# A change to a kernel

A Trainium2 kernel in Tile. Each change is traced through the code before it is run; then its result is given, and at the end why.

## The inputs

From the reference program:

~~~python
D_MODEL = 1024
BATCH = 1
SEQ = 512
DEPTH = 2
N_A_LAYERS = DEPTH // 2
N_B_LAYERS = DEPTH - N_A_LAYERS
N_DENSE_FFN = (DEPTH + 1) // 2
N_MOE_FFN = DEPTH // 2
S5_GROUP = 16
S5_GROUPS = D_MODEL // S5_GROUP
S5_STATE = 64
S5_DT_MIN = 1e-3
S5_DT_MAX = 1e-1
MLA_HEADS = 8
QK_NOPE = 128
QK_ROPE = 64
V_DIM = 128
Q_LORA = 256
KV_LORA = 128
ROPE_THETA = 10000.0
Q_BLOCK = 128
FFN_DIM = 2816
N_EXPERTS = 8
TOP_K = 2
EXPERT_DIM = 3584
ROUTE_BLOCK = 128
ALPHA = (2.0 * DEPTH) ** 0.25
BETA = (8.0 * DEPTH) ** -0.25
LN_EPS = 1e-5
RMS_EPS = 1e-6
kernel_name = 'yoco_s5_mla_moe_deepnorm'
~~~

The reference program's inputs, by name, type and shape:

~~~text
x: float32 [1, 512, 1024]
s5_lam_re: float32 [1, 64, 64]
s5_lam_im: float32 [1, 64, 64]
s5_log_step: float32 [1, 64]
s5_b_re: float32 [1, 64, 64, 16]
s5_b_im: float32 [1, 64, 64, 16]
s5_c_re: float32 [1, 64, 16, 64]
s5_c_im: float32 [1, 64, 16, 64]
s5_d: float32 [1, 1024]
s5_w_glu: float32 [1, 1024, 2048]
mla_q_w_a: float32 [1, 1024, 256]
mla_q_norm: float32 [1, 256]
mla_q_w_b: float32 [1, 256, 1536]
mla_o_w: float32 [1, 1024, 1024]
kv_w_a: float32 [1024, 192]
kv_norm: float32 [128]
kv_w_b: float32 [128, 2048]
ffn_w_in: float32 [1, 1024, 5632]
ffn_w_out: float32 [1, 2816, 1024]
moe_router: float32 [1, 1024, 8]
moe_w_in: float32 [1, 8, 1024, 7168]
moe_w_out: float32 [1, 8, 3584, 1024]
ln_g: float32 [2, 2, 1024]
ln_b: float32 [2, 2, 1024]
~~~

## The kernel

This version passes the check below. Parts that the changes do not touch are left out, as marked.

~~~python
import math
from contextlib import ExitStack
import concourse.bass as bass
import concourse.tile as tile
from concourse import mybir
F = mybir.dt.float32
R = mybir.dt.float32r
H = mybir.dt.float16
I32 = mybir.dt.int32
AF = mybir.ActivationFunctionType
OP = mybir.AluOpType
AX = mybir.AxisListType
D = 1024
KD = 8
SEQ = 512
TT = 4
G, NP, GC = 64, 64, 16
# ... lines 18 to 21 left out
HEADS = 8
NE = 8
ED = 3584
CH = 256
NCH = ED // CH
CAPS = (168, 152, 144, 136, 132, 128, 124, 120)
PLAN = ((4,), (0, 7), (1, 6), (2,), (3,), (5,))
DUE = ((0, 7), (1, 6), (2, 3), (), (5,), ())
RANKS = [r for ph in PLAN for r in ph]
LAST = RANKS[-1]
BASES = {r: sum(CAPS[q] for q in RANKS[:i]) for i, r in enumerate(RANKS)} | {LAST: 0}
SLOTS = sum(CAPS) - CAPS[LAST]
MOE = [(r, c) for ph in PLAN for c in range(NCH) for r in ph]
ALPHA = math.sqrt(2.0)
NEG = -1.0e30
WS = 1024.0
XS = 16.0
HS = 16.0
LNS = 608
# ... lines 41 to 49 left out
class Stream:
# ... lines 51 to 63 left out
    def convert(self, upto, alloc=None, eng=None, scale=None):
        nc = self.k.nc
        eng = eng or nc.vector
# ... lines 67 to 92 left out
class Kernel:
# ... lines 94 to 108 left out
    def consts(self):
# ... lines 110 to 112 left out
        nc.gpsimd.iota(jp, pattern=[[1, 128]], base=0, channel_multiplier=-1)
        self.ident = p.tile([128, 128], F, name="ident")
        nc.vector.tensor_scalar(self.ident, jp, 0.0, None, op0=OP.is_equal)
        self.identr = p.tile([128, 128], R, name="identr")
        nc.vector.tensor_scalar(self.identr, jp, 0.0, None, op0=OP.is_equal)
        self.identh = p.tile([128, 128], H, name="identh")
        nc.vector.tensor_scalar(self.identh, jp, 0.0, None, op0=OP.is_equal)
        self.maskr = p.tile([128, 128], R, name="maskr")
        nc.vector.tensor_scalar(self.maskr, jp, 0.0, NEG, op0=OP.is_gt, op1=OP.mult)
        self.before = p.tile([128, 128], H, name="before")
        nc.vector.tensor_scalar(self.before, jp, 0.0, None, op0=OP.is_gt)
        self.ones = p.tile([128, 128], H, name="ones")
        nc.vector.memset(self.ones, 1.0)
        self.sm = self.pool("small", "left")
    def small(self, shape, name, dtype=F, bufs=4):
        return self.sm.tile(shape, dtype, name=name, tag=name, bufs=bufs)
    def rsqrt(self, vs, mul, add):
        V = self.nc.vector
        n = vs[0].shape[1]
        w = [(v, *(self.small([128, 4], "rs_" + c)[:, :n] for c in "hyt")) for v in vs]
        for v, h, y, t in w:
            V.tensor_scalar(h, v, -0.5 * mul, -0.5 * add, op0=OP.mult, op1=OP.add)
        for v, h, y, t in w:
            V.tensor_scalar(y.bitcast(I32), h.bitcast(I32), -0.5, RSQRT, op0=OP.mult, op1=OP.add)
        for _ in range(3):
# ... lines 138 to 148 left out
    def load_gb(self, layer, which, eng=None):
        g = self.gbp.tile([128, 2, D], F, name="gb", tag="gb", bufs=1)
        for i, n in enumerate(("ln_g", "ln_b")):
            src = self.A[n][layer, which]
            (eng or self.nc.gpsimd).dma_start(g[:, i], bass.AP(tensor=src.tensor, offset=src.offset, ap=[[0, 128], [1, D]]))
        self.gb = g
        self.junk = self.gbp.tile([128, D], mybir.dt.bfloat16, name="junk", tag="junk", bufs=1)
    def ln(self, x, sums):
        m = self.ln_sq(x, sums)
        yield
        self.ln_norm([m])
        yield
        self.ln_gb(x)
        yield
    def ln_sq(self, x, sums):
        nc = self.nc
        V = nc.vector
        nm = self.small([128, 1], "ln_nm")
        if sums.shape[1] == 2:
            V.tensor_scalar(nm, sums[:, 0:1], sums[:, 1:2], -1.0 / D, op0=OP.add, op1=OP.mult)
        else:
            V.tensor_reduce(nm, sums, axis=AX.X, op=OP.add)
            V.tensor_scalar(nm, nm, -1.0 / D, None, op0=OP.mult)
        ss = self.small([128, 1], "ln_ss")
        nc.scalar.activation(self.junk, x, AF.Square, bias=nm, accum_out=ss)
        return x, nm, ss
    def ln_norm(self, ms):
        nc = self.nc
        rs = self.rsqrt([ss for _, _, ss in ms], 1.0 / D, 1e-5)
        nbs = [self.small([128, 1], "ln_nb") for _ in ms]
        for (x, nm, ss), r, nb in zip(ms, rs, nbs):
            nc.vector.tensor_mul(nb, nm, r)
        for (x, nm, ss), r, nb in zip(ms, rs, nbs):
# ... lines 182 to 189 stand in the diff
        return self.ps.tile([128, 512], F, name=name, tag="ps", bufs=8)
    def transpose_tt(self, src, tt):
        nc = self.nc
        for hf in range(2):
            p = self.bank()
            for i in range(4):
                k = hf * 4 + i
                nc.tensor.transpose(p[:, i * 128:(i + 1) * 128], src[:, k * 128:(k + 1) * 128], self.ident)
            pv = p.rearrange("p (k t) -> p k t", k=4)
            hi = self.xh[:, hf * 4:hf * 4 + 4, tt * 128:(tt + 1) * 128]
            nc.scalar.activation(hi, pv, AF.Copy)
            nc.vector.tensor_sub(self.xl[:, hf * 4:hf * 4 + 4, tt * 128:(tt + 1) * 128], pv, hi.bitcast(F))
    def warm(self, n):
        p = self.bank("warm").rearrange("p (a b) -> p a b", a=4)
        for _ in range(n):
            self.nc.tensor.matmul(p, self.identr, self.identr[:, None].to_broadcast([128, 4, 128]), start=True, stop=True)
    def mm3(self, out, lh, ll, rh, rl, first, last, **kw):
        mm = self.nc.tensor.matmul
        mm(out, lh, rh, start=first, stop=False, **kw)
        mm(out, lh, rl, start=False, stop=False, **kw)
        mm(out, ll, rh, start=False, stop=last, **kw)
# ... lines 211 to 215 left out
    def glu_mms(self, acc, tt, kp, w):
        ts = slice(tt * 128, (tt + 1) * 128)
        for j in range(2):
            k = 2 * kp + j
            o = k % 4 * 512
            self.mm3(acc, self.xh[:, k, ts], self.xl[:, k, ts], w[0][:, o:o + 512], w[1][:, o:o + 512], k == 0, k == KD - 1)
    def glu_quarter(self, q, st, before=None):
        acc = [self.bank("glu") for _ in range(TT)]
        for kp in range(4):
# ... lines 225 to 228 left out
            for tt in range(TT):
                self.glu_mms(acc[tt], tt, kp, w)
                if kp == 3:
                    self.glu_evac(q, tt, acc[tt])
    def glu_last(self, st):
        ws = [st.out.pop(i) for i in (6, 7)]
        ln = []
        for tt in range(TT):
            acc = self.bank("glu")
# ... lines 238 to 240 left out
            for kp in range(4):
                self.glu_mms(acc, tt, kp, ws[kp // 2])
            if tt in (1, 2):
                next(ln[tt - 1])
            if tt >= 2:
                self.transpose_tt(self.X[:, tt - 2], tt - 2)
            if tt == 3:
                next(ln[2])
            self.glu_evac(3, tt, acc)
            ln.append(self.ln(self.X[:, tt], self.lsum[:, tt]))
            next(ln[tt])
            if tt < 2:
                next(ln[tt])
        next(ln[2])
        next(ln[3])
        next(ln[3])
        return [st.out.pop(self.c_ffn + i) for i in range(2)]
    def glu_evac(self, q, tt, acc):
# ... lines 259 to 263 left out
        nc.vector.scalar_tensor_tensor(x, x, ALPHA, sg, op0=OP.mult, op1=OP.add, accum_out=self.lsum[:, tt, q:q + 1])
# ... lines 265 to 284 left out
    def ffn_f(self, f, w, t0, t1):
# ... lines 286 to 299 left out
        hh, hl = (h[:, f % 2, t0:t1] for h in self.h[f // 2])
        nc.scalar.activation(hh, sg, AF.Copy)
        nc.vector.tensor_sub(hl, sg, hh.bitcast(F))
    def slot(self, name, dtype=R, low=False):
        shape = [128, 4096 if dtype == H else 2048]
        if low:
            return self.sl.tile(shape, dtype, name=name, tag="s8", bufs=2)
        return self.sp.tile(shape, dtype, name=name, tag="s8", bufs=9)
    def pair(self):
        return self.slot("wh"), self.slot("wl")
    def ffn_out(self, st):
        nchunk = NF // 2
        acc = [[self.bank() for _ in range(2)] for _ in range(TT)]
# ... lines 313 to 319 left out
        for tt in range(TT):
# ... lines 321 to 329 left out
    def residual(self, tt, acc):
        sums = self.small([128, 2], "res_s")
        for hf in range(2):
            x = self.X[:, tt, hf * 512:(hf + 1) * 512]
            self.nc.vector.scalar_tensor_tensor(x, x, ALPHA, acc[hf], op0=OP.mult, op1=OP.add,
                                                accum_out=sums[:, hf:hf + 1])
# ... lines 336 to 367 left out
        self.ch, self.cl = view(self.slot("ch")), view(self.slot("cl"))
# ... lines 369 to 371 left out
    def mla_a(self, tt, wa):
# ... lines 373 to 384 left out
        ss = self.small([128, 2], "ss")
# ... lines 386 to 410 left out
    def mla_rope_q(self, tt, w):
# ... lines 412 to 419 left out
        q4, t2 = (r[:, i * 512:(i + 1) * 512].rearrange("p (h v n) -> p h v n", h=HEADS, v=2) for i in range(2))
# ... lines 421 to 435 left out
        for hf in range(2):
# ... lines 437 to 445 left out
        for tt in range(TT):
# ... lines 447 to 523 left out
    def mla(self, st):
        nc = self.nc
        c0 = self.c_mla
        X = self.X
        ln = []
        for tt, acc in enumerate(self.ffn_out(st)):
# ... lines 530 to 595 left out
        for h in range(HEADS + 1):
            if h == HEADS:
                wq = wk = qk = self.qa = self.ch = self.cl = None
            for qb in range(TT):
                if h:
                    low = self.mla_pt(qb)
# ... lines 602 to 628 left out
        self.lg = None
        for tt in range(TT):
# ... lines 631 to 635 left out
            acc = [self.bank() for _ in range(2)]
            for c in range(4):
                self.out_mms(acc, (self.xh[:, 2 * c:2 * c + 2], self.xl[:, 2 * c:2 * c + 2]), tt, wo[c], c == 0, c == 3)
            ln = self.residual(tt, acc)
            next(ln)
# ... lines 641 to 651 left out
        self.dump("x3", X)
    def route_setup(self):
        nc = self.nc
        self.wr = self.mp.tile([128, KD, NE], F, name="wr")
        nc.sync.dma_start(self.wr, self.A["moe_router"][0].rearrange("(k p) e -> p k e", p=128))
        self.xfh, self.xfl = (self.slot(n, H, low=True).rearrange("p (t d) -> p t d", t=TT) for n in ("xfh", "xfl"))
        self.x3t = self.slot("x3t", F).rearrange("p (b k t) -> p b k t", b=2, k=KD)
    def route_t(self, tt):
        nc = self.nc
        x = self.X[:, tt]
        xt = self.x3t[:, tt % 2]
        for hf in range(2):
            p = self.bank()
            for i in range(4):
                k = hf * 4 + i
                nc.tensor.transpose(p[:, i * 128:(i + 1) * 128], x[:, k * 128:(k + 1) * 128], self.ident)
            pv = p.rearrange("p (k t) -> p k t", k=4)
            if hf:
                nc.scalar.activation(xt[:, 4:8], pv, AF.Copy)
            else:
                nc.vector.tensor_copy(xt[:, 0:4], pv)
    def route_l(self, tt):
        nc = self.nc
        if self.lg is None:
            self.lg = self.bank("lg")
        lg = self.lg
        xt = self.x3t[:, tt % 2]
        for k in range(KD):
            nc.tensor.matmul(lg[:, tt * NE:(tt + 1) * NE], xt[:, k], self.wr[:, k], start=k == 0, stop=k == KD - 1)
    def route_x(self, tt):
        nc = self.nc
        x = self.X[:, tt]
        nc.scalar.activation(self.xfh[:, tt], x, AF.Copy, scale=XS)
        nc.vector.scalar_tensor_tensor(self.xfl[:, tt], x, XS, self.xfh[:, tt], op0=OP.mult, op1=OP.subtract)
    def route(self, lg):
        nc = self.nc
        p = self.rp
        V = nc.vector
        bc = lambda a, s: a.to_broadcast(s)
        self.iof = p.tile([128, 256], F, name="iof")
        nc.gpsimd.iota(self.iof, pattern=[[1, 256]], base=0, channel_multiplier=0,
                       allow_small_or_imprecise_dtypes=True)
        self.capb = p.tile([128, 2, NE], F, name="capb")
        for r in range(NE):
            V.memset(self.capb[:, 0, r:r + 1], float(CAPS[r]))
            V.memset(self.capb[:, 1, r:r + 1], float(BASES[r]))
        s3 = [128, TT, NE]
        def t3(name):
            return p.tile(s3, F, name=name)
        def t2(name, n=TT):
            return p.tile([128, n], F, name=name)
        ev = self.iof[:, :NE]
        em = p.tile([128, NE], F, name="em")
        V.tensor_scalar(em, ev, -64.0, None, op0=OP.add)
# ... lines 706 to 744 stand in the diff
        V.tensor_reduce(rk, gt, axis=AX.X, op=OP.add)
        rh = p.tile(s88, F, name="rh")
        V.tensor_tensor(rh, bc(rk[:, None, :], s88), bc(ev[:, :, None], s88), op=OP.is_equal)
        tmp = p.tile(s88, F, name="tmp88")
        V.tensor_mul(tmp, rh, bc(ev[:, None, :], s88))
        ordf = t2("ordf", NE)
        V.tensor_reduce(ordf, tmp, axis=AX.X, op=OP.add)
# ... lines 752 to 766 stand in the diff
            cr = t2("cr", NE)
            V.tensor_reduce(cr, tmp2, axis=AX.X, op=OP.add)
# ... lines 769 to 780 stand in the diff
            nc.scalar.activation(e, d, AF.Exp)
            g = [t2("g0"), t2("g1")]
# ... lines 783 to 788 stand in the diff
            rf = t2("rf")
            own = t2("own")
            rl = bc(rh[:, LAST, None, :], s3)
            for i in range(2):
                V.tensor_mul(t, oh[i], rl)
                V.tensor_reduce(own, t, axis=AX.X, op=OP.add)
                V.tensor_scalar(own, own, -1.0, 1.0, op0=OP.mult, op1=OP.add)
                gi = t2(f"gi{i}")
                V.tensor_mul(gi, g[i], own)
                self.gate.append(gi)
# ... lines 799 to 804 stand in the diff
            self.G = t3("Gd")
            V.tensor_mul(self.G, oh[0], bc(g[0][:, :, None], s3))
# ... lines 807 to 815 stand in the diff
        sel = self.hp.tile([128, TT, max(CAPS)], H, name="sel", tag="sel", bufs=2)
# ... lines 817 to 822 stand in the diff
        n = min(512 // cap, 4)
        for part, x in enumerate((self.xfh, self.xfl)):
            for k0 in range(0, KD, n):
                k1 = min(k0 + n, KD)
                p = self.gbank()
                for k in range(k0, k1):
                    for tt in range(TT):
                        nc.tensor.matmul(p[:, (k - k0) * cap:(k - k0 + 1) * cap], x[:, tt, k * 128:(k + 1) * 128],
                                         sel[:, tt, :cap], start=tt == 0, stop=tt == TT - 1)
                pv = p[:, :(k1 - k0) * cap].rearrange("p (k s) -> p k s", s=cap)
                if share and (part + k0 // n) % 2:
                    nc.vector.tensor_copy(t[:, part, k0:k1], pv)
                else:
                    nc.scalar.activation(t[:, part, k0:k1], pv, AF.Copy)
                if k1 == KD and part:
# ... lines 838 to 848 stand in the diff
    def moe_load(self, upto):
        nc = self.nc
        wi = self.A["moe_w_in"][0].rearrange("e (k p) (v f) -> p e k v f", p=128, v=2)
        wo = self.A["moe_w_out"][0].rearrange("e (f p) d -> p e f d", p=128)
        while self.nload < min(upto, 3 * NE * NCH):
            i, part = divmod(self.nload, 3)
            r, c = MOE[i]
            e = self.ereg[r]
            t = self.big.tile([128, 2048], F, name="mraw", tag="r8", bufs=6)
            if part < 2:
                nc.sync.dma_start(t.rearrange("p (k f) -> p k f", k=KD),
                                  wi[:, bass.ds(e, 1), :, part, c * CH:(c + 1) * CH].rearrange("p o k f -> p (o k) f"))
            else:
                nc.sync.dma_start(t.rearrange("p (f d) -> p f d", d=D),
                                  wo[:, bass.ds(e, 1), 2 * c:2 * c + 2].rearrange("p o f d -> p (o f) d"))
            self.mraw[i, part] = t
            self.nload += 1
    def moe_conv(self, i, part):
        nc = self.nc
        if i >= NE * NCH:
            return
        raw = self.mraw.pop((i, part))
        if part == 0:
            w = self.wp.tile([128, 2, 2, KD * CH], H, name="wi", tag="wf", bufs=2)
            w = [w[:, 0], w[:, 1]]
            w += [self.op.tile([128, 2 * D], H, name=n, tag=n, bufs=3) for n in ("woh", "wol")]
            self.mw[i] = w
        wih, wil, woh, wol = self.mw[i]
        hi, lo = (wih[:, part], wil[:, part]) if part < 2 else (woh, wol)
        nc.scalar.activation(hi, raw, AF.Copy, scale=WS)
        self.mlo.append((3 * i + part, lo, raw, hi))
    def moe_lo(self):
        if self.mlo:
            n, lo, raw, hi = self.mlo.pop(0)
            self.nc.vector.scalar_tensor_tensor(lo, raw, WS, hi, op0=OP.mult, op1=OP.subtract)
            self.moe_load(n + 7)
    def moe_in(self, i, ft):
        nc = self.nc
        r, c = MOE[i]
        cap = CAPS[r]
        wih, wil = self.mw[i][:2]
        xh, xl = self.xe[r]
        p = self.gbank()
        for v in range(2):
            for k in range(KD):
                s = slice(k * CH + ft * 128, k * CH + (ft + 1) * 128)
                self.mm3(p[:, v * cap:(v + 1) * cap], wih[:, v, s], wil[:, v, s], xh[:, k], xl[:, k],
                         k == 0, k == KD - 1)
        sg = self.hp.tile([128, max(CAPS)], F, name="hs", tag="hs", bufs=3)[:, :cap]
        h = self.hp.tile([128, max(CAPS)], F, name="hf", tag="hf", bufs=3)[:, :cap]
        nc.scalar.activation(sg, p[:, :cap], AF.Silu, scale=1.0 / (WS * XS))
# ... lines 900 to 906 stand in the diff
        r, c = MOE[i]
        cap = CAPS[r]
        woh, wol = self.mw.pop(i)[2:]
        direct = cap <= 128
        if c == 0:
            n = 2 if direct else 3
            self.y[r] = self.py.tile([128, n, 512], F, name=f"y{n}", tag=f"y{n}", bufs=1)
        y = self.y[r]
        for ft in range(2):
            hh, hl = self.mh.pop((i, ft))
            first, last = c == 0 and ft == 0, c == NCH - 1 and ft == 1
            if direct:
                for hf in range(2):
                    s = slice(ft * D + hf * 512, ft * D + (hf + 1) * 512)
                    self.mm3(y[:cap, hf], hh, hl, woh[:, s], wol[:, s], first, last)
                continue
            for dt in range(KD):
                b, o = divmod(dt, 3)
                s = slice(ft * D + dt * 128, ft * D + (dt + 1) * 128)
                self.mm3(y[:, b, o * cap:(o + 1) * cap], woh[:, s], wol[:, s], hh, hl, first and o == 0, last,
                         skip_group_check=True)
    def moe_y(self, r):
        nc = self.nc
        cap = CAPS[r]
        y = self.y.pop(r)
        if cap <= 128:
            yr = self.hp.tile([128, D], F, name="yr", tag="yr", bufs=2)
            for hf in range(2):
                nc.scalar.activation(yr[:cap, hf * 512:(hf + 1) * 512], y[:cap, hf], AF.Copy, scale=1.0 / (WS * HS))
            nc.gpsimd.dma_start(self.Y[BASES[r]:BASES[r] + cap], yr[:cap])
            return
        ys = self.hp.tile([128, 3, 512], F, name="ys", tag="ys", bufs=1)
        for b in range(3):
            n = (2 if b == 2 else 3) * cap
            nc.scalar.activation(ys[:, b, :n], y[:, b, :n], AF.Copy, scale=1.0 / (WS * HS))
        self.ys[r] = ys
    def moe_rows(self, r):
        nc = self.nc
        cap = CAPS[r]
        ys = self.ys.pop(r)
        for s0 in range(0, cap, 128):
            n = min(128, cap - s0)
            yr = self.hp.tile([128, D], F, name="yr", tag="yr", bufs=2)
            for hf in range(2):
                p = self.gbank()
                for i in range(4):
                    b, o = divmod(hf * 4 + i, 3)
                    nc.tensor.transpose(p[:n, i * 128:(i + 1) * 128], ys[:, b, o * cap + s0:o * cap + s0 + n], self.ident)
                nc.scalar.activation(yr[:n, hf * 512:(hf + 1) * 512], p[:n], AF.Copy)
                if hf:
                    row = BASES[r] + s0
                    nc.gpsimd.dma_start(self.Y[row:row + n], yr[:n])
# ... lines 959 to 986 stand in the diff
        self.mraw, self.mw, self.mh, self.ys, self.mlo, self.y = {}, {}, {}, {}, [], {}
        self.nload = 0
        self.moe_load(6)
        for r in PLAN[0]:
            for _ in self.dispatch(r, True):
                pass
        for part in range(3):
            self.moe_conv(0, part)
            self.moe_lo()
        self.moe_conv(1, 0)
# ... lines 997 to 1003 stand in the diff
        at = [0] * len(PLAN)
        rows = []
        def fill(i):
            if rows and next(rows[0], True) is True:
                rows.pop(0)
            p = phase[min(i, tot - 1)]
            at[p] += 1
            while work[p] and done[p] * steps[p] < pieces[p] * at[p]:
                done[p] += 1
                if next(work[p][0], True) is True:
                    work[p].pop(0)
                    done[p] -= 1
# ... lines 1016 to 1023 stand in the diff
                self.moe_in(i, 0)
                self.moe_conv(i + 1, 2)
                self.moe_lo()
                fill(i)
                self.moe_in(i, 1)
                self.moe_conv(i + 2, 0)
                self.moe_lo()
                if MOE[i][1] == NCH - 1:
                    del self.xe[MOE[i][0]]
            if i < tot:
                fill(i)
            if i > 0:
                self.moe_out(i - 1)
                r, c = MOE[i - 1]
                if c == NCH - 1 and r != LAST:
                    self.moe_y(r)
                    if r in self.ys:
                        rows.append(self.moe_rows(r))
        for w in work:
            for g in w:
                list(g)
    def finish(self):
        nc = self.nc
# ... lines 1047 to 1092 stand in the diff
    def general(self, flag):
        nc, tc = self.nc, self.tc
        V = nc.vector
        reg = nc.values_load(flag[0:1, 0:1], min_val=0, max_val=1,
                             skip_runtime_bounds_check_because="the result of a comparison")
        with tc.If(reg > 0):
            p = self.pool("general", "right")
            ps = self.pool("general_ps", None, space=bass.MemoryType.PSUM)
            xt = p.tile([128, KD, 512], F, name="gxt")
            acc = p.tile([128, TT, D], F, name="gacc")
            for tt in range(TT):
                for k in range(KD):
                    b = ps.tile([128, 512], F, name="gp", tag="gp", bufs=6)
                    nc.tensor.transpose(b[:, :128], self.X[:, tt, k * 128:(k + 1) * 128], self.ident)
                    V.tensor_copy(xt[:, k, tt * 128:(tt + 1) * 128], b[:, :128])
                V.tensor_scalar(acc[:, tt], self.X[:, tt], ALPHA, None, op0=OP.mult)
            for e in range(NE):
                wi = self.A["moe_w_in"][0, e].rearrange("(k p) (v f) -> p k v f", p=128, v=2)
                wo = self.A["moe_w_out"][0, e].rearrange("(f p) d -> p f d", p=128)
                with tc.For_i(0, ED // 128, 1) as f:
                    w = p.tile([128, KD, 2, 128], F, name="gw", tag="gw", bufs=1)
                    for v in range(2):
                        nc.sync.dma_start(w[:, :, v], wi[:, :, v, bass.ds(f * 128, 128)])
                    w2 = p.tile([128, D], F, name="gw2", tag="gw2", bufs=1)
                    nc.sync.dma_start(w2, wo[:, bass.ds(f, 1)].rearrange("p o d -> p (o d)"))
                    b = [ps.tile([128, 512], F, name="gp", tag="gp", bufs=6) for _ in range(2)]
                    for v in range(2):
                        for k in range(KD):
                            nc.tensor.matmul(b[v], w[:, k, v], xt[:, k], start=k == 0, stop=k == KD - 1)
# ... lines 1122 to 1124 left out
                    for tt in range(TT):
                        for hf in range(2):
                            y = ps.tile([128, 512], F, name="gp", tag="gp", bufs=6)
                            nc.tensor.matmul(y, h[:, tt * 128:(tt + 1) * 128], w2[:, hf * 512:(hf + 1) * 512],
                                             start=True, stop=True)
                            a = acc[:, tt, hf * 512:(hf + 1) * 512]
                            V.scalar_tensor_tensor(a, y, self.G[:, tt, e:e + 1], a, op0=OP.mult, op1=OP.add)
            for tt in range(TT):
                sums = self.small([128, 1], "fin_s")
                V.tensor_reduce(sums, acc[:, tt], axis=AX.X, op=OP.add)
                list(self.ln(acc[:, tt], sums))
                nc.sync.dma_start(self.out[0, tt * 128:(tt + 1) * 128], acc[:, tt])
            ps.release()
            p.release()
    def s5_loads(self):
        nc = self.nc
        A = self.A
# ... lines 1142 to 1151 left out
        for i, n in enumerate(("s5_b_re", "s5_b_im")):
# ... lines 1153 to 1157 left out
        for i, n in enumerate(("s5_c_re", "s5_c_im")):
            src = A[n][0].rearrange("g c p -> (g c) p").rearrange("(k q) p -> q k p", q=128)
            for r in range(2):
                nc.sync.dma_start(self.cin[:, i, :, r], src)
# ... lines 1162 to 1168 left out
    def s5_tile(self, name, shape=(128, 32), dtype=F):
        return self.r2.tile(list(shape), dtype, name="s5_" + name)
    def s5_params(self):
        nc = self.nc
        V = nc.vector
        T = self.s5_tile
# ... lines 1175 to 1177 left out
        ps = self.bank()
# ... lines 1179 to 1209 left out
        nc.scalar.activation(sh, th, AF.Sin, scale=0.5)
# ... lines 1211 to 1218 left out
        m1 = T("m1")
# ... lines 1220 to 1286 left out
    def cmul(self, eng, dst, x, cf, g0, g1, conj=False):
# ... lines 1288 to 1303 left out
        return bass.AP(tensor=x.tensor, offset=x.offset + x.ap[1][0], ap=[x.ap[0], [-x.ap[1][0], 2]] + list(x.ap[2:]))
# ... lines 1305 to 1323 left out
    def s5_a(self, eng, h):
        A = self.wp.tile([128, 2, 16, L * GC], F, name="s5_A", tag="wf", bufs=2)
        at = lambda t0, t1: A[:, :, :, t0 * GC:t1 * GC]
# ... lines 1327 to 1333 left out
    def s5_in(self, h, A, E):
        nc = self.nc
        V = nc.vector
        S = self.S
        V.memset(S[:, :, h * 16:h * 16 + 16, 0:1], 0.0)
        def trans(b, hh):
            p = self.bank()
            at = self.r3.tile([128, 2, 2, 128], F, name="s5_at", tag="s5_at", bufs=2)
# ... lines 1342 to 1348 left out
        for b in range(4):
            q = self.bank()
            for hh in range(2):
                at = nxt
                if 2 * b + hh < 7:
                    nxt = trans(b + hh, 1 - hh)
                for i in range(2):
                    g = (h * 16 + b * 4 + hh * 2 + i) * 2
                    for part in range(2):
                        o = ((hh * 2 + i) * 2 + part) * 64
                        for par in range(2):
                            rows = slice(par * 64, par * 64 + 64)
# ... lines 1361 to 1366 left out
        V = self.nc.vector
# ... lines 1368 to 1372 left out
        for part in range(2):
# ... lines 1374 to 1376 left out
        V = self.nc.vector
        hs = slice(h * 16, h * 16 + 16)
        dec = self.dec[:, hs].rearrange("p g j -> p (g j)")
        for part in range(2):
# ... lines 1381 to 1385 left out
    def s5_c(self):
        nc = self.nc
        for part in range(2):
            for hf in range(2):
# ... lines 1390 to 1394 left out
                for par in range(2):
                    rows = slice(par * 64, par * 64 + 64)
                    nc.scalar.activation(self.O[rows, part, hf * 16:hf * 16 + 16, 0:GC], pv[rows, :, par], AF.Copy,
                                         scale=-1.0 if part else 1.0)
# ... lines 1399 to 1403 left out
    def s5_dd(self):
        V = self.nc.vector
# ... lines 1406 to 1410 left out
        ps = self.bank()
# ... lines 1412 to 1418 left out
    def s5_bz(self, h):
        hs = slice(h * 16, h * 16 + 16)
        for par in range(2):
            rows = slice(par * 64, par * 64 + 64)
# ... lines 1423 to 1427 left out
    def s5_k(self, h):
        nc = self.nc
        mm = nc.tensor.matmul
        T = self.T[h]
        K = self.big.tile([128, 2, 4, 128], F, name="s5_K", tag="r8", bufs=6)
        for v in range(2):
            b = self.bank()
            for k in range(4):
# ... lines 1436 to 1439 left out
                own, late = ([[self.bz[:, part * 1024 + pr * 64 + sh:part * 1024 + pr * 64 + sh + 64]
# ... lines 1441 to 1456 left out
    def s5_y(self, dp):
# ... lines 1458 to 1460 left out
        T = self.T[dp // 2]
        halves = [slice(par * 64, par * 64 + 64) for par in range(2)]
        for i in range(2):
            dt = 2 * dp + i
            p = self.bank()
            for q in range(4):
                pr = dt * 4 + q
# ... lines 1468 to 1480 left out
            x.t[h] = self.big.tile([128, 4, 512], R, name=n, tag="r8", bufs=6)
# ... lines 1482 to 1493 left out
    def run(self):
# ... lines 1495 to 1498 left out
        self.Y = dram.tile([SLOTS, D], F, name="Y")
        psA = self.ps = self.pool("psA", None, space=bass.MemoryType.PSUM)
        self.wp = self.pool("w", "right")
        self.big = self.pool("big", "left")
        if phases != "moe":
# ... lines 1504 to 1556 left out
            self.X = self.pool("x", "left").tile([128, TT, D], F, name="X")
            nc.sync.dma_start(self.X, self.A["x"][0].rearrange("(t p) d -> p t d", p=128))
            self.gbp = self.pool("gb", "left")
            self.tp = self.pool("glu_t", "left")
            self.lsum = self.small([128, TT, 4], "lsum", bufs=1)
# ... lines 1562 to 1577 left out
            def ahead(kp):
                if kp == 2:
                    st.load(10, lambda: self.slot("raw", F))
# ... lines 1581 to 1584 left out
            self.dump("x1", self.X)
# ... lines 1586 to 1590 left out
        else:
            self.X = self.pool("x", "left").tile([128, TT, D], F, name="X")
            self.gbp = self.pool("gb", "left")
            self.mp = self.pool("mla", "left")
            self.sl = self.pool("s8_low", "right")
            self.sp = self.pool("s8", "right")
            nc.gpsimd.dma_start(self.X, self.A["x3"].rearrange("(t p) d -> p t d", p=128))
            self.route_setup()
            self.lg = None
            for tt in range(TT):
                self.route_t(tt)
                self.route_l(tt)
                self.route_x(tt)
            self.x3t = None
            self.sp.release()
# ... lines 1606 to 1616 stand in the diff
        self.py = self.pool("psY", None, space=bass.MemoryType.PSUM)
        self.xep = self.pool("xe", "left")
        self.xe = {}
# ... lines 1620 to 1626 stand in the diff
        self.xep.release()
        self.py.release()
        self.pg.release()
        self.general(flag)
        self.close()
def body(tc, A, out, dev=None):
    with tc.manual_schedule():
        Kernel(tc, A, out, dev).run()
_INS = ['x', 's5_lam_re', 's5_lam_im', 's5_log_step', 's5_b_re', 's5_b_im', 's5_c_re', 's5_c_im',
        's5_d', 's5_w_glu', 'mla_q_w_a', 'mla_q_norm', 'mla_q_w_b', 'mla_o_w', 'kv_w_a', 'kv_norm', 'kv_w_b',
        'ffn_w_in', 'ffn_w_out', 'moe_router', 'moe_w_in', 'moe_w_out', 'ln_g', 'ln_b']
_OUTS = [((1, 512, 1024), 'float32')]
def rope_table():
# ... lines 1640 to 1642 left out
    return np.stack([np.cos(ang), -np.sin(ang), np.sin(ang)], axis=1).astype(np.float32)
def kernel(**inputs):
# ... lines 1645 to 1650 left out
    aps = {n: nc.dram_tensor(f"in_{n}_dram", a.shape, mybir.dt.from_np(a.dtype), kind="ExternalInput").ap()
           for n, a in arrays.items()}
    outs = [nc.dram_tensor(f"out_{i}_dram", s, mybir.dt.from_np(_np.dtype(d)), kind="ExternalOutput").ap()
            for i, (s, d) in enumerate(_OUTS)]
# ... lines 1655 to 1658 left out
~~~

## The check

Each version is built for the chip and then run in the instruction-level simulator with its race detector on. The run must end, and the outputs must be finite and agree with the reference within bounds. A version can fail by a data race, a semaphore race, a deadlock, NaN or inf, wrong values, a read of memory that it has not written, or a refusal by the build. The simulator fills memory that was never written with NaN and refuses most reads of bytes that still belong to an earlier tile. Tile gives a tile its slot at its first write; tiles of one tag take their slots in the order in which the code first writes them, while other ready work may be reordered; a deadlock over slots is found when the kernel is built. The race detector takes semaphore waits and drains, with what follows from them, as order. Queue order serves between TensorE's matmuls and transposes, except in the row-tile case below; on another engine it does not order a compute instruction's write after an earlier compute instruction's read, whatever the distance. It also counts as data races, when nothing orders them, two engines on one PSUM bank and 32-partition quadrant, reads included; two matmuls from different row tiles of one tiling mode into one bank and quadrant; and two Pool instructions in which different Q7 cores both read or both write the same 16 partitions, the cores being counted from each operand's start partition. A wait on an engine's compute instruction covers its earlier compute instructions. Most reads of SBUF or PSUM bytes last written under another tensor's name are refused, padding included.

## Change 1, to the kernel above

~~~diff
--- before.py
+++ after.py
@@ -182,8 +182,8 @@
             nc.scalar.activation(x, x, AF.Identity, scale=r, bias=nb)
     def ln_gb(self, x, cut=LNS):
         nc = self.nc
-        g, b = self.gb[:, 0], self.gb[:, 1]
-        for eng, c in ((nc.vector, slice(0, cut)), (nc.gpsimd, slice(cut, D))):
+        g, b = self.gb[:x.shape[0], 0], self.gb[:x.shape[0], 1]
+        for eng, c in ((nc.vector, slice(0, cut)), (nc.gpsimd, slice(cut, D)))[cut == 0:]:
             eng.tensor_mul(x[:, c], x[:, c], g[:, c])
             eng.tensor_add(x[:, c], x[:, c], b[:, c])
     def bank(self, name="ps"):
@@ -706,39 +706,27 @@
         emb = bc(em[:, None, :], s3)
         lt = t3("lt")
         V.tensor_copy(lt, lg[:, :TT * NE].rearrange("p (t e) -> p t e", t=TT))
-        m, oh = [], []
-        cur = lt
-        for i in range(2):
-            mi = t2(f"m{i}")
-            V.tensor_reduce(mi, cur, axis=AX.X, op=OP.max)
-            eq = t3(f"eq{i}")
-            V.tensor_tensor(eq, cur, bc(mi[:, :, None], s3), op=OP.is_equal)
-            V.tensor_mul(eq, eq, emb)
-            ix = t2(f"ix{i}")
-            V.tensor_reduce(ix, eq, axis=AX.X, op=OP.min)
-            o = t3(f"oh{i}")
-            V.tensor_tensor(o, emb, bc(ix[:, :, None], s3), op=OP.is_equal)
-            m.append(mi)
-            oh.append(o)
-            if i == 0:
-                cur = t3("l2")
-                V.scalar_tensor_tensor(cur, o, -3.0e38, lt, op0=OP.mult, op1=OP.add)
+        m0, m1, l2 = t2("f0"), t2("f1"), t3("l2")
         M = p.tile(s3, H, name="M")
-        V.tensor_add(M, oh[0], oh[1])
+        V.tensor_reduce(m0, lt, axis=AX.X, op=OP.max)
+        V.tensor_tensor(l2, lt, bc(m0[:, :, None], s3), op=OP.is_equal)
+        V.scalar_tensor_tensor(l2, l2, -3.0e38, lt, op0=OP.mult, op1=OP.add)
+        V.tensor_reduce(m1, l2, axis=AX.X, op=OP.max)
+        V.tensor_tensor(M, lt, bc(m1[:, :, None], s3), op=OP.is_ge)
         mc = p.tile([128, TT + 1, NE], H, name="mc")
-        V.memset(mc[:, 0], 0.0)
-        for tt in range(TT):
-            V.tensor_add(mc[:, tt + 1], mc[:, tt], M[:, tt])
+        with nc.allow_low_precision("small integers"):
+            V.tensor_reduce(mc[:, TT], M.rearrange("p t e -> p e t"), axis=AX.X, op=OP.add)
         pc = self.bank()
         nc.tensor.matmul(pc[:, 0:NE], self.ones, mc[:, TT], start=True, stop=True)
+        V.memset(mc[:, 0], 0.0)
+        for tt in range(TT - 1):
+            V.tensor_add(mc[:, tt + 1], mc[:, tt], M[:, tt])
         pp = self.bank()
         nc.tensor.matmul(pp[:, :TT * NE], self.before, M.rearrange("p t e -> p (t e)"), start=True, stop=False)
         nc.tensor.matmul(pp[:, :TT * NE], self.ones, mc[:, 0:TT].rearrange("p t e -> p (t e)"), start=False, stop=True)
         s88 = [128, NE, NE]
-        cnt = t2("cnt", NE)
-        V.tensor_copy(cnt, pc[:, :NE])
         key = t2("key", NE)
-        V.scalar_tensor_tensor(key, cnt, 8.0, ev, op0=OP.mult, op1=OP.subtract)
+        V.scalar_tensor_tensor(key, pc[:, :NE], 8.0, ev, op0=OP.mult, op1=OP.subtract)
         gt = p.tile(s88, F, name="gt")
         V.tensor_tensor(gt, bc(key[:, None, :], s88), bc(key[:, :, None], s88), op=OP.is_gt)
         rk = t2("rk", NE)
@@ -752,15 +740,17 @@
         self.order = p.tile([128, NE], I32, name="order")
         V.tensor_copy(self.order, ordf)
         pm = t3("pm")
+        V.scalar_tensor_tensor(pm, pp[:, :TT * NE].rearrange("p (t e) -> p t e", t=TT), 1.0, M, op0=OP.add, op1=OP.mult)
+        self.pr = p.tile([128, TT, NE], F, name="pr")
+        s4 = [128, TT, NE, NE]
+        t4 = p.tile(s4, F, name="t4")
+        V.tensor_mul(t4, bc(rh[:, None], s4), bc(pm[:, :, None, :], s4))
+        V.tensor_reduce(self.pr, t4, axis=AX.X, op=OP.add)
+        cnt = t2("cnt", NE)
         pos = t3("pos")
-        V.tensor_copy(pos, pp[:, :TT * NE].rearrange("p (t e) -> p t e", t=TT))
-        V.scalar_tensor_tensor(pm, pos, 1.0, M, op0=OP.add, op1=OP.mult)
-        self.pr = p.tile([128, TT, NE], F, name="pr")
-        s4 = [128, NE, NE]
-        for tt in range(TT):
-            t4 = p.tile(s4, F, name="t4", tag="t4", bufs=2)
-            V.tensor_mul(t4, rh, bc(pm[:, tt, None, :], s4))
-            V.tensor_reduce(self.pr[:, tt], t4, axis=AX.X, op=OP.add)
+        def keep():
+            V.tensor_copy(cnt, pc[:, :NE])
+            V.tensor_copy(pos, pp[:, :TT * NE].rearrange("p (t e) -> p t e", t=TT))
         def late():
             tmp2 = p.tile(s88, F, name="tmp88b")
             V.tensor_mul(tmp2, rh, bc(cnt[:, None, :], s88))
@@ -769,12 +759,44 @@
             V.tensor_tensor(cr, cr, self.capb[:, 0], op=OP.is_gt)
             self.over = t2("over", 1)
             V.tensor_reduce(self.over, cr, axis=AX.X, op=OP.add)
+            two = t2("two", 1)
+            V.tensor_reduce(two, mc[:, TT], axis=AX.X, op=OP.add)
+            V.tensor_scalar(two, two, float(2 * TT), None, op0=OP.is_gt)
+            V.tensor_add(self.over, self.over, two)
+            cl = t2("cl", 1)
+            V.tensor_reduce(cl, tmp2[:, LAST], axis=AX.X, op=OP.add)
+            V.tensor_scalar(two, cl, 1.0, None, op0=OP.is_lt)
+            V.tensor_add(self.over, self.over, two)
+            self.empty = p.tile([128, CAPS[LAST]], H, name="empty")
+            V.tensor_scalar(self.empty, self.iof[:, :CAPS[LAST]], cl, None, op0=OP.is_ge)
+            self.first = t2("first")
+            V.tensor_scalar(self.first, self.pr[:, :, LAST], 1.0, None, op0=OP.is_equal)
+            yield
+            m, oh = [], []
+            cur = lt
+            for i in range(2):
+                mi = t2(f"m{i}")
+                V.tensor_reduce(mi, cur, axis=AX.X, op=OP.max)
+                eq = t3(f"eq{i}")
+                V.tensor_tensor(eq, cur, bc(mi[:, :, None], s3), op=OP.is_equal)
+                V.tensor_mul(eq, eq, emb)
+                ix = t2(f"ix{i}")
+                V.tensor_reduce(ix, eq, axis=AX.X, op=OP.min)
+                o = t3(f"oh{i}")
+                V.tensor_tensor(o, emb, bc(ix[:, :, None], s3), op=OP.is_equal)
+                m.append(mi)
+                oh.append(o)
+                yield
+                if i == 0:
+                    cur = t3("lb")
+                    V.scalar_tensor_tensor(cur, o, -3.0e38, lt, op0=OP.mult, op1=OP.add)
             V.tensor_mul(tmp2, rh, bc(self.capb[:, 1, :, None], s88))
             be = t2("be", NE)
             V.tensor_reduce(be, tmp2.rearrange("p r e -> p e r"), axis=AX.X, op=OP.add)
             row = t3("row")
             V.tensor_tensor(row, pos, bc(be[:, None, :], s3), op=OP.add)
             V.tensor_scalar(row, row, float(SLOTS - 1), None, op0=OP.min)
+            yield
             d = t2("gd")
             V.tensor_sub(d, m[1], m[0])
             e = t2("ge")
@@ -783,6 +805,7 @@
             V.tensor_scalar(g[1], e, 1.0, None, op0=OP.add)
             V.reciprocal(g[0], g[1])
             V.tensor_mul(g[1], e, g[0])
+            yield
             self.gate = []
             self.rows = []
             t = t3("trow")
@@ -799,6 +822,7 @@
                 V.tensor_mul(t, oh[i], row)
                 V.tensor_reduce(rf, t, axis=AX.X, op=OP.add)
                 V.tensor_mul(rf, rf, own)
+                yield
                 ri = p.tile([128, TT], I32, name=f"ri{i}")
                 V.tensor_copy(ri, rf)
                 self.rows.append(ri)
@@ -807,9 +831,12 @@
             V.tensor_mul(t, oh[1], bc(g[1][:, :, None], s3))
             V.tensor_add(self.G, self.G, t)
             V.tensor_mul(t, self.G, rl)
-            self.glast = t2("glast")
-            V.tensor_reduce(self.glast, t, axis=AX.X, op=OP.add)
-        return late
+            self.aux = p.tile([128, TT, 2], F, name="aux")
+            nc.gpsimd.iota(self.aux[:, :, 0], pattern=[[128, TT]], base=0, channel_multiplier=1,
+                           allow_small_or_imprecise_dtypes=True)
+            V.tensor_reduce(self.aux[:, :, 1], t, axis=AX.X, op=OP.add)
+            yield
+        return keep, late
     def dispatch(self, r, share=False):
         nc = self.nc
         cap = CAPS[r]
@@ -817,6 +844,9 @@
         for tt in range(TT):
             nc.vector.tensor_scalar(sel[:, tt, :cap], self.iof[:, 1:cap + 1], self.pr[:, tt, r:r + 1], None,
                                     op0=OP.is_equal)
+            if r == LAST:
+                nc.vector.scalar_tensor_tensor(sel[:, tt, :cap], self.empty, self.first[:, tt:tt + 1], sel[:, tt, :cap],
+                                               op0=OP.mult, op1=OP.add)
         yield
         t = self.xep.tile([128, 2 * KD * max(CAPS)], H, name="xe", tag="xe", bufs=4)[:, :2 * KD * cap]
         t = t.rearrange("p (a k s) -> p a k s", a=2, k=KD)
@@ -838,11 +868,8 @@
                     self.xe[r] = (t[:, 0], t[:, 1])
                 yield
         if r == LAST:
-            p = self.gbank()
-            for tt in range(TT):
-                nc.tensor.matmul(p[:cap, tt * 128:(tt + 1) * 128], sel[:, tt, :cap], self.identh, start=True, stop=True)
-            self.selt = self.hp.tile([128, 512], R, name="selt")
-            nc.scalar.activation(self.selt[:cap], p[:cap], AF.Copy)
+            self.sel32 = self.hp.tile([128, TT, cap], F, name="sel32")
+            nc.scalar.activation(self.sel32, sel[:, :, :cap], AF.Copy)
             yield
     def gbank(self):
         return self.pg.tile([128, 512], F, name="gu", tag="gu", bufs=3)
@@ -900,7 +927,7 @@
         nc.vector.scalar_tensor_tensor(h, p[:, cap:2 * cap], HS / (WS * XS), sg, op0=OP.mult, op1=OP.mult)
         hh = self.hp.tile([128, max(CAPS)], H, name="hh", tag="hh", bufs=5)[:, :cap]
         hl = self.hp.tile([128, max(CAPS)], H, name="hl", tag="hl", bufs=5)[:, :cap]
-        nc.vector.tensor_copy(hh, h)
+        nc.scalar.activation(hh, h, AF.Copy)
         nc.vector.tensor_sub(hl, h, hh)
         self.mh[i, ft] = (hh, hl)
     def moe_out(self, i):
@@ -959,28 +986,65 @@
                 yield
     def moe_sum(self):
         nc = self.nc
-        self.acc = [self.slot("acc", F, low=True).rearrange("p (t d) -> p t d", t=2) for _ in range(2)]
-        self.acc = [a[:, t] for a in self.acc for t in range(2)]
+        V = nc.vector
+        cap = CAPS[LAST]
+        acc = [self.slot("acc", F, low=True).rearrange("p (t d) -> p t d", t=2) for _ in range(2)]
+        acc = [a[:, t] for a in acc for t in range(2)]
         for tt in range(TT):
-            nc.gpsimd.tensor_scalar(self.acc[tt], self.X[:, tt], ALPHA, None, op0=OP.mult)
+            nc.gpsimd.tensor_scalar(acc[tt], self.X[:, tt], ALPHA, None, op0=OP.mult)
+        for _ in range(4):
             yield
+        todo = [(tt, i) for tt in range(TT) for i in range(2)]
         yg = []
-        def add():
-            tt, i, y = yg.pop(0)
-            nc.vector.scalar_tensor_tensor(self.acc[tt], y, self.gate[i][:, tt:tt + 1], self.acc[tt], op0=OP.mult,
-                                           op1=OP.add)
+        room = [self.xep.tile([128, KD * max(CAPS)], F, name="yg", tag="xe", bufs=4)[:, :D] for _ in range(3)]
+        room += [self.hp.tile([128, D], F, name="yr", tag="yr", bufs=2) for _ in range(2)]
+        def gather():
+            if todo:
+                y = room[-len(todo) % 5]
+                tt, i = todo.pop(0)
+                nc.gpsimd.indirect_dma_start(out=y, out_offset=None, in_=self.Y,
+                                             in_offset=bass.IndirectOffsetOnAxis(ap=self.rows[i][:, tt:tt + 1], axis=0))
+                yg.append(y)
+        def end(tt):
+            self.ln_gb(acc[tt], 0)
+            nc.gpsimd.dma_start(self.out[0, tt * 128:(tt + 1) * 128], acc[tt])
+        for _ in range(5):
+            gather()
+        yield
+        yield
+        va = self.py.tile([128, 3, 512], F, name="va", tag="y3", bufs=1)
+        m = self.sums = []
         for tt in range(TT):
             for i in range(2):
-                if len(yg) == 2:
-                    add()
-                    yield
-                y = self.hp.tile([128, D], F, name="yr", tag="yr", bufs=2)
-                nc.gpsimd.indirect_dma_start(out=y, out_offset=None, in_=self.Y,
-                                             in_offset=bass.IndirectOffsetOnAxis(ap=self.rows[i][:, tt:tt + 1], axis=0))
-                yg.append((tt, i, y))
-        for _ in range(2):
+                yield
+                sums = self.small([128, 1], "fin_s")
+                V.scalar_tensor_tensor(acc[tt], yg.pop(0), self.gate[i][:, tt:tt + 1], acc[tt], op0=OP.mult, op1=OP.add,
+                                       accum_out=sums)
+                gather()
+            m.append(self.ln_sq(acc[tt], sums))
+            if tt == 3:
+                end(1)
             yield
-            add()
+            for b in range(3):
+                n = 2 if b == 2 else 512
+                src = self.aux[:, tt] if b == 2 else acc[tt][:, b * 512:(b + 1) * 512]
+                nc.tensor.matmul(va[:cap, b, :n], self.sel32[:, tt], src, start=tt == 0, stop=tt == TT - 1)
+            if tt == 2:
+                end(0)
+            if tt % 2:
+                yield
+                self.ln_norm(m[tt - 1:tt + 1])
+        yield
+        self.va = room[0]
+        for b in range(2):
+            nc.scalar.activation(self.va[:cap, b * 512:(b + 1) * 512], va[:cap, b], AF.Copy)
+        self.tok = self.hp.tile([128, 1], I32, name="tok")
+        V.tensor_copy(self.tok[:cap], va[:cap, 2, 0:1])
+        self.gs = self.hp.tile([128, 1], F, name="gs")
+        V.tensor_scalar(self.gs[:cap], va[:cap, 2, 1:2], 1.0 / (WS * HS), None, op0=OP.mult)
+        for tt in (2, 3):
+            yield
+            end(tt)
         yield
     def moe(self, late):
         tot = len(MOE)
@@ -997,7 +1061,7 @@
         work = [[g for r in due for g in [self.dispatch(r)]] for due in DUE]
         work[-1].append(self.moe_sum())
         pieces = [sum(1 + 2 * -(-KD // min(512 // CAPS[r], 4)) + (r == LAST) for r in due) for due in DUE]
-        pieces[-1] = 13
+        pieces[-1] = 24
         phase = [p for p, ph in enumerate(PLAN) for _ in range(NCH * len(ph))]
         steps = [2 * (NCH * len(ph) - 1) for ph in PLAN]
         done = [0] * len(PLAN)
@@ -1016,8 +1080,8 @@
             if p == len(DUE) - 2 and not any(work[:-1]):
                 self.xfh = self.xfl = None
         for i in range(tot + 1):
-            if i == 2 * NCH:
-                late()
+            if i == NCH:
+                rows.append(late())
             if i < tot:
                 self.moe_conv(i + 1, 1)
                 self.moe_lo()
@@ -1047,46 +1111,32 @@
         V = nc.vector
         p = self.hp
         cap = CAPS[LAST]
-        bad = p.tile([128, TT + 1], H, name="bad")
-        V.tensor_copy(bad[:, TT:], self.over)
+        bad = p.tile([128, TT + 2], H, name="bad")
+        V.memset(bad, 0.0)
+        def check(i, ss):
+            ok = self.small([128, 1], "ok")[:ss.shape[0]]
+            V.tensor_scalar(ok, ss, 3.0e38, None, op0=OP.is_lt)
+            V.tensor_scalar(bad[:ss.shape[0], i:i + 1], ok, -1.0, 1.0, op0=OP.mult, op1=OP.add)
+        V.tensor_copy(bad[:, TT + 1:], self.over)
+        for tt in range(TT):
+            check(tt, self.sums[tt][2])
         y = self.y.pop(LAST)
-        yh, yl = (p.tile([128, D], R, name=n, tag="yr", bufs=2).rearrange("p (v d) -> p v d", v=2) for n in ("yh", "yl"))
+        v = self.va[:cap]
+        sums = self.small([128, 2], "res_s")[:cap]
         for hf in range(2):
-            nc.scalar.activation(yh[:cap, hf], y[:cap, hf], AF.Copy, scale=1.0 / (WS * HS))
-            V.scalar_tensor_tensor(yl[:cap, hf], y[:cap, hf], 1.0 / (WS * HS), yh[:cap, hf].bitcast(F), op0=OP.mult,
-                                   op1=OP.subtract)
-        m = []
-        def add(tt):
-            sums = self.small([128, 2], "res_s")
-            for hf in range(2):
-                b = self.gbank()
-                for i, part in enumerate((yh, yl)):
-                    nc.tensor.matmul(b, self.selt[:cap, tt * 128:(tt + 1) * 128], part[:cap, hf], start=i == 0, stop=i == 1)
-                a = self.acc[tt][:, hf * 512:(hf + 1) * 512]
-                V.scalar_tensor_tensor(a, b, self.glast[:, tt:tt + 1], a, op0=OP.mult, op1=OP.add,
-                                       accum_out=sums[:, hf:hf + 1])
-            m.append(self.ln_sq(self.acc[tt], sums))
-        def end(tt, cut):
-            self.ln_gb(self.acc[tt], cut)
-            nc.sync.dma_start(self.out[0, tt * 128:(tt + 1) * 128], self.acc[tt])
-        add(0)
-        add(1)
-        add(2)
-        self.ln_norm(m[0:2])
-        add(3)
-        end(0, 480)
-        end(1, 480)
-        self.ln_norm(m[2:4])
-        end(2, 480)
-        end(3, LNS)
-        for tt in range(TT):
-            ok = self.small([128, 1], "ok")
-            V.tensor_scalar(ok, m[tt][2], 3.0e38, None, op0=OP.is_lt)
-            V.tensor_scalar(bad[:, tt:tt + 1], ok, -1.0, 1.0, op0=OP.mult, op1=OP.add)
+            c = slice(hf * 512, (hf + 1) * 512)
+            V.scalar_tensor_tensor(v[:, c], y[:cap, hf], self.gs[:cap], v[:, c], op0=OP.mult, op1=OP.add,
+                                   accum_out=sums[:, hf:hf + 1])
+        m = self.ln_sq(v, sums)
+        self.ln_norm([m])
+        self.ln_gb(v)
+        nc.gpsimd.indirect_dma_start(out=self.out.rearrange("b s d -> (b s) d"),
+                                     out_offset=bass.IndirectOffsetOnAxis(ap=self.tok[:cap], axis=0), in_=v, in_offset=None)
+        check(TT, m[2])
         ps = self.gbank()
-        nc.tensor.matmul(ps[:, :TT + 1], self.ones, bad, start=True, stop=True)
+        nc.tensor.matmul(ps[:, :TT + 2], self.ones, bad, start=True, stop=True)
         nb = p.tile([128, 1], F, name="nb")
-        V.tensor_reduce(nb, ps[:, :TT + 1], axis=AX.X, op=OP.add)
+        V.tensor_reduce(nb, ps[:, :TT + 2], axis=AX.X, op=OP.add)
         flag = self.rp.tile([128, 1], I32, name="flag")
         V.tensor_scalar(flag, nb, 0.0, None, op0=OP.is_gt)
         return flag
@@ -1606,11 +1656,12 @@
         if phases == "dense":
             return self.close()
         self.rp = self.pool("route", "left")
-        late = self.route(self.lg)
+        keep, late = self.route(self.lg)
         self.load_gb(1, 1)
         self.ereg = [nc.values_load(self.order[0:1, r:r + 1], engines=[mybir.EngineType.SP], min_val=0, max_val=NE - 1,
                                     skip_runtime_bounds_check_because="a sum of at most one index under 8")
                      for r in range(NE)]
+        keep()
         psA.release()
         self.hp = self.pool("moe_h", "right")
         self.pg = self.pool("psG", None, space=bass.MemoryType.PSUM)
@@ -1620,7 +1671,7 @@
         self.op = self.pool("moe_out", "left")
         self.moe(late)
         flag = self.finish()
-        self.acc = None
+        self.va = None
         self.hp.release()
         self.sl.release()
         self.op.release()
~~~

### Trace

1. Hunks in order.
 - `ln_gb`: gb is sliced to x's partitions, and the vector half is dropped at cut 0.
 - `route`: M comes from `is_ge` against the second maximum; `mc[:, TT]` from one reduce; `key` reads PSUM bank `pc`; `pr` uses one 4-D product; `keep` copies `pc` and `pp`.
 - `late`: now a generator. It adds `two`, `cl`, `empty`, `first` and `aux`, and drops `glast`.
 - `dispatch`: for LAST, sel also fills empty slots; `sel32` replaces `selt`.
 - `moe_in`: `hh` is copied on ScalarE.
 - `moe_sum`: room of three `xe` and two `yr` tiles, five gathers at once, bank tile `va` on tag `y3`, layer norm and output DMAs.
 - `moe`: `pieces[-1] = 24`; `late()` is queued in `rows` at i = 14.
 - `finish`: works on `va`, then scatters to `out`.
 - `run`: `keep()` is called before `psA.release()`.

2. Route. l2 is lt with its maximum pushed to about -3e38, so `lt >= m1` marks the top two. With ties more than two may be marked; `two` compares the count per partition with 2*TT = 8 and raises `over`. A tie for the maximum pushes both down, so m1 is a third value and M has three or more marks, which `two` also sees. `key` has one PSUM input, `pc`, and one SBUF input, `ev`, which is legal for VectorE. `mc[:, 0]` is memset before the adds that read it, and `mc[:, TT]` has its own writer. `keep()` stands before `psA.release()`, and no printed line between takes another bank. This closes.

3. `late`. Does it finish before its readers? It has 1 + 2 + 1 + 1 + 2 + 1 = 8 yields. It joins `rows` at i = 14 ahead of `moe_rows(4)`, since `moe_y(4)` is emitted at the end of i = 14. With two fills per i it is done around i = 18. `empty` and `first` are read by dispatch(5) in phase 4 (i = 84 on), `aux` in phase 5. Closed by `rows.append(late())` at `i == NCH`.

4. Empty slots. `iof[:, :128]` is 0..127, so `is_ge` with `cl` marks slots s >= count, and `first` is one for the single token with pr = 1. Empty columns hence repeat that token, and the scatter writes identical rows for duplicates. The Trainium skill's DMA page says one of such duplicates lands; equal bytes make the choice irrelevant. `cl < 1` raises `over`. Finite values follow.

5. `moe_sum` slots on tag `xe`, bufs = 4. Sizes: 8*168*4 = 5376 bytes against 2*8*168*2 = 5376, equal. In phase 5 the live tile is rank 5's, and rank 3's is deleted at i = 97. 1 + 3 = 4 fits. `va` on `y3` follows rank 3's accumulator, whose evacuation is emitted in `moe_y(3)` at the end of i = 98, while rank 5 has cap 128 and uses `y2`. Fits.

6. Room rotation: `room[-len(todo) % 5]` with todo 8, 7, 6, 5, 4 gives 2, 3, 4, 0, 1, then 3, 2, 1 give 2, 3, 4. Each refill follows the add that consumed the same buffer. Rooms 3 and 4 are the two `yr` tiles, so the second and third gathers first write them. Is tag `yr`, bufs = 2, free by then?

7. Pacing. Phases start at i = 0, 14, 42, 70, 84, 98. steps[5] = 2*13 = 26 and pieces[5] = 24, so after the n-th fill of phase 5 the generator has been advanced ceil(24n/26) times: n = 1, 2, 3, 4, 5 give 1, 2, 3, 4, 5. Advances 1 to 4 stop at `for _ in range(4): yield`. Advance 5 builds `room` and issues all five gathers. That is fill 5, the first fill of i = 100.

8. Rank 3 has cap 136 > 128, so it goes through `ys` and `moe_rows`. Its last chunk is i = 97, so `moe_out(97)`, `moe_y(3)` and `rows.append(self.moe_rows(r))` stand at the end of i = 98, after fills 1 and 2. `moe_rows` yields inside the `hf` loop, so its advances are:
 - fill 3: s0 = 0, hf = 0, first write of tile A (`yr`);
 - fill 4: s0 = 0, hf = 1, then the DMA of A to Y;
 - fill 5: s0 = 128, hf = 0, first write of tile B (`yr`);
 - fill 6: s0 = 128, hf = 1, then the DMA of B to `self.Y[row:row + n]`, n = 8.
 Within a fill, `rows` is advanced before `work[p]`. Earlier entries of `rows` are gone: rank 2's was appended at i = 84.

9. So in fill 5 the order is: B's first half written, then gathers into room 2, room 3 (tile C of `yr`) and room 4 (tile D of `yr`). A and B occupy both slots. C can take A's after A's DMA. D needs B's slot, but B still has a ScalarE write and a Pool-queue DMA that appear only in fill 6. Could other work be pulled ahead of D's gather to free B? B's DMA writes Y, and D's gather, earlier in the code, reads `in_=self.Y`, whole. That write must follow the read. D waits for B's release, B's release waits for B's DMA, and B's DMA waits for D's read. On the Pool queue the DMA also stands behind the gather. The cycle holds either way.

10. Does the old pacing shed light on it? With 13 pieces, advance 5 came at n = 9 (ceil(13*9/26) = 5), after `moe_rows(3)` had ended at fill 7. The change to 24 removed that distance, and the `range(4)` delay does not restore it, since fill 5 is before fill 6.

11. A secondary consequence: were slots no obstacle, the gathers would be traced before rank 3's rows 128..135 reach Y. A token routed there would read unwritten bytes. This depends on counts and comes after the slot cycle.

12. Remaining places. `hh` on ScalarE is an SBUF copy with its read by `tensor_sub` tracked. The five `va` groups use one bank per b, start at tt 0, and bank 2 takes two columns. `sel32` and `acc` are both fp32. `self.tok` and `self.gs` are written over `:cap`, read over `:cap`. `bad` is memset first, with TT + 2 = 6 columns, matching the reduce. The scatter to `out` and the earlier row DMAs are all on the Pool queue and touch overlapping rows; the order would need completion waits, and nothing printed shows those being absent.

13. Weighing: the slot cycle on tag `yr` rests only on counted fills and exists on every schedule, and it is met while the kernel is built, before any value. The forecast is a deadlock: D's gather waits on tile B, whose last accesses come behind that gather.

Verdict before the run: it deadlocks (chance of passing: 8 in 100).

### Result

The version deadlocked.

~~~text
DeadlockException: Deadlock detected!
Tile yr_23888 (needed by I-23897, InstDMACopy from kernel.py::1005) is waiting for a slot of tag 'yr' (without tag= or offset=, a tile's tag is its name) of pool 'moe_h' (bufs=2); all of that tag's slots are held by yr_23877, yr_23887.
Tile mraw_24420 (needed by I-24421, InstDMACopy from kernel.py::889) is waiting for a slot of tag 'r8' of pool 'big' (bufs=6); all of that tag's slots are held by mraw_24115, mraw_24136, mraw_24197, mraw_24271, mraw_24290, mraw_24351.
If the tiles on a line above must be live at the same time, raise bufs= for their tag or give some of them another tag.
  line 1706, in kernel: with tile.TileContext(nc) as tc:
~~~

## Trying a fix

Step 9 found this: yr_23888 is tile D, its slots held by yr_23877 (B) and yr_23887 (C); the mraw wait likely follows from it. Gathers must follow `moe_rows(3)`, done in fill 7, so two yields and `pieces[-1]` grow.

~~~diff
--- before.py
+++ after.py
@@ -993,5 +993,5 @@
         for tt in range(TT):
             nc.gpsimd.tensor_scalar(acc[tt], self.X[:, tt], ALPHA, None, op0=OP.mult)
-        for _ in range(4):
+        for _ in range(6):
             yield
         todo = [(tt, i) for tt in range(TT) for i in range(2)]
@@ -1062,5 +1062,5 @@
         work[-1].append(self.moe_sum())
         pieces = [sum(1 + 2 * -(-KD // min(512 // CAPS[r], 4)) + (r == LAST) for r in due) for due in DUE]
-        pieces[-1] = 24
+        pieces[-1] = 26
         phase = [p for p, ph in enumerate(PLAN) for _ in range(NCH * len(ph))]
         steps = [2 * (NCH * len(ph) - 1) for ph in PLAN]
@@ -1121,4 +1121,5 @@
         for tt in range(TT):
             check(tt, self.sums[tt][2])
+        self.sums = None
         y = self.y.pop(LAST)
         v = self.va[:cap]
~~~

With 26 pieces over 26 steps, advance 7 falls in fill 7, after `moe_rows(3)` has traced B's DMA and ended, so C and D find free slots and the gathers follow every write to Y. All 26 yields fit in 28 fills. The remaining risk is a fault hidden so far, chiefly the scatter into `out` with repeated rows or its order after the row DMAs. Chance of passing: 72 in 100.

The patched version passed the check.

The run confirms the diagnosis: the patch cures the slot cycle; the patched version was not run on a chip. "Gathers must follow `moe_rows(3)`, done in fill 7" is stricter than the order needs: its last DMA is in fill 6, where `rows` steps before `work[p]`. In the patched version `moe_sum` starts its gathers in fill 7, where change 1 had them in fill 5; by this count fill 6 would have done. `self.sums = None` was not tested alone and is not proven necessary.

## Why change 1 failed

The deciding rule is the stated one: tiles of one tag are first written in the order of the code, and a slot comes free only after its holder's last access. Before the change, 13 pieces over 26 steps put advance 5 of `moe_sum` in fill 9, after `moe_rows(3)` had ended in fill 7. That distance kept the two users of tag `yr` apart.

On a chip. The build stops while the instructions are being ordered, so no program exists and nothing reaches a chip.

The trace in hindsight. The forecast was right, by the real cause. Steps 7 to 9 decided it, and step 10 also holds: 13·8 = 104 = 4·26 leaves fill 8 at advance 4, so advance 5 came at fill 9.

Step 12 is false at "The five `va` groups": `for b in range(3)` gives three.

Step 11's second fault, gathers traced before rows 128 to 135 reach `Y`, never ran. The patched version does not have it, as its gathers come in fill 7 and that DMA in fill 6. Step 12 left the order of the scatter and the row DMAs open. The deadlock does not settle it; the patched version keeps those lines, and the check found no race in them.

To carry over. When a change re-paces interleaved generators that share a tag, count per fill where each first writes its tiles and where the last use of the other's tile is emitted. Where a new tile needs a slot whose holder's last use stands later in the code, ask whether that use has to wait, through data or queue order, for the new tile's first write; if it does, the build deadlocks.
